# A change to a kernel

A Trainium2 kernel in raw Bass. Each change is traced through the code before it is run; then its result is given, and at the end why.

## The inputs

From the reference program:

~~~python
D_MODEL = 1024
BATCH = 1
SEQ = 128
DEPTH = 2
DEC_BATCH = 1
DEC_SEQ = 512
PAST_LEN = 128
GRID_W = 64
BLOCK = 128
A_HEADS = 8
A_KV_HEADS = 2
A_HEAD_DIM = 64
WINDOW = 128
B_HEADS = 4
B_DK = 128
B_DV = 128
CHUNK = 64
SHORT_CONV = 3
C_HEADS = 8
C_Q_LORA = 384
C_KV_LORA = 256
C_NOPE = 128
C_ROPE = 64
C_V = 128
D_FF = 2816
FFN_CONV = 3
ROPE_BASE = 10000.0
EPS = 1e-6
N_MOD = 6
A_Q = A_HEADS * A_HEAD_DIM
A_KV = A_KV_HEADS * A_HEAD_DIM
B_QK = B_HEADS * B_DK
B_VW = B_HEADS * B_DV
B_CONV_CH = 2 * B_QK + B_VW
EVEN_IN = A_Q + 2 * A_KV + B_CONV_CH + B_VW + 4 * B_HEADS
EVEN_OUT = A_Q + B_VW
ODD_IN = C_Q_LORA + C_KV_LORA + C_ROPE
kernel_name = "hybrid_diffusion_prefix_trunk_step"
~~~

The reference program's inputs, by name, type and shape:

~~~text
x_prompt: float32 [1, 128, 1024]
x_sample: float32 [1, 512, 1024]
cache_attn_k: float32 [1, 1, 128, 2, 64]
cache_attn_v: float32 [1, 1, 128, 2, 64]
state_delta_fwd: float32 [1, 1, 4, 128, 128]
state_delta_bwd: float32 [1, 1, 4, 128, 128]
cache_mla_ckv: float32 [1, 1, 128, 256]
cache_mla_kpe: float32 [1, 1, 128, 64]
c: float32 [1, 1024]
c_ctx: float32 [1024]
w_mod: float32 [2, 1024, 6144]
b_mod: float32 [2, 6144]
norm_pre: float32 [2, 2, 1024]
norm_post: float32 [2, 2, 1024]
ffn_w_up: float32 [2, 1024, 5632]
ffn_conv: float32 [2, 3, 5632]
ffn_w_down: float32 [2, 2816, 1024]
ev_w_in: float32 [1, 1024, 2832]
ev_conv: float32 [1, 3, 1536]
ev_a_log: float32 [1, 2, 4]
ev_dt_bias: float32 [1, 2, 4]
ev_sink: float32 [1, 8]
ev_out_norm: float32 [1, 128]
ev_w_out: float32 [1, 1024, 1024]
od_w_in: float32 [1, 1024, 704]
od_q_norm: float32 [1, 384]
od_kv_norm: float32 [1, 256]
od_w_q_up: float32 [1, 384, 1536]
od_w_kv_up: float32 [1, 256, 2048]
od_w_out: float32 [1, 1024, 1024]
~~~

## The kernel

This version passes the check below. Parts that the changes do not touch are left out, as marked.

~~~python
from contextlib import ExitStack
import numpy as np
import concourse.bass as bass
from concourse import mybir
ALU = mybir.AluOpType
ACT = mybir.ActivationFunctionType
AX_X = mybir.AxisListType.X
F32 = mybir.dt.float32
F32R = mybir.dt.float32r
P = 128
D = 1024
KD = D // P
PROMPT, SAMPLE, PAST = 128, 512, 128
P0, S0 = 1, 130
TW = 644
HW = TW // 2
CONDS = ((0, P0, P0 + PROMPT), (1, S0, S0 + SAMPLE))
TILES = [P0] + [S0 + P * t for t in range(SAMPLE // P)]
NT = len(TILES)
GRID_W = 64
A_HEADS, A_HD = 8, 64
A_Q, A_KV = 512, 128
B_HEADS = 4
C_HEADS, C_Q, C_KV, C_NOPE, C_ROPE, C_V = 8, 384, 256, 128, 64, 128
D_FF = 2816
FCH = D_FF // P
FH = FCH // 2
EPS = 1e-6
BIG = 1e30
LEVELS = 7
KMAX = FH
V_C, V_PRE, V_POST, V_ECONV, V_QN, V_KVN, V_ON = 0, 16, 48, 80, 116, 119, 121
# ... lines 33 to 40 stand in the diff
    row, col = i[:, None], i[None, :]
    out = np.zeros((P, N_CONST, P), np.float32)
    out[:, C_ID] = row == col
# ... lines 44 to 52 left out
    ang = np.concatenate([(t // GRID_W).astype(np.float32)[:, None] * inv,
                          (t % GRID_W).astype(np.float32)[:, None] * inv], axis=-1)
    cos, sin = np.cos(ang), np.sin(ang)
# ... lines 56 to 65 stand in the diff
        out[:, C_LEVEL + lv] = -low.astype(np.float32)
        out[:, C_LEVEL + LEVELS + lv] = -low.T.astype(np.float32)
# ... lines 68 to 79 left out
def build(nc, a, outs):
# ... lines 81 to 90 left out
    def S(name):
        if name not in sems:
            sems[name] = stack.enter_context(nc.semaphore(name))
        return sems[name]
# ... lines 95 to 99 left out
        before = NORMS[:[name for name, _, _ in NORMS].index(tag)]
# ... lines 101 to 110 left out
    def both(kind, c, n):
        return S(kind), 2 * n - 1 + c
# ... lines 113 to 116 left out
    def region(n):
        o = at[0]
        at[0] += al(n)
        return o
    def place(name, shape, off, dt=F32):
        return nc.alloc_sbuf_tensor_at(name, [P] + shape, dt, offset=BASE + 4 * off)
    R_X = region(KD * TW)
    R_H = region(2 * KD * TW)
    R_G = region(2 * al(FH * TW))
    R_F = region(KD * TW)
    R_RAW = region(2 * KMAX * P)
# ... lines 128 to 134 stand in the diff
    R_SC = region(48)
    R_T = region(6 * al(TW))
# ... lines 137 to 141 left out
    Gl = place("g_lo", [FH, TW], R_G + al(FH * TW), F32R)
    F = place("f_t", [KD, TW], R_F)
    RAW = [place(f"w_raw{s}", [KMAX, P], R_RAW + s * KMAX * P) for s in range(2)]
# ... lines 145 to 151 stand in the diff
    PG = [[place(f"post_gain{l}{i}", [16], R_MOD + 256 + 16 * (2 * l + i)) for i in range(2)] for l in range(2)]
    EPSC = place("eps", [8], R_EPS)
# ... lines 154 to 158 left out
    TN = [tslot("scaled0", 4), tslot("scaled1", 5)]
    U = [tslot("u0", 0), tslot("u1", 1)]
# ... lines 161 to 167 stand in the diff
    SCE = place("silu_e", [16], R_SC + 16)
    SCR = place("silu_r", [16], R_SC + 32)
    QA = place("qa_ka_va", [6, TW], R_G)
    QKV = place("qkv_b", [12, TW], R_G + 6 * TW)
    SG = place("silu_gate", [4, TW], R_G + 18 * TW)
    AB = tslot("ab_rows", 4)
    KTOK = place("k_tok", [NT, 4, P], R_F)
# ... lines 175 to 185 left out
    BETA = gate("beta", NT * 8)
    GC = gate("decay_sum", NT * 8)
    GT = gate("decay_total", NT * 8)
    EB = gate("beta_decay", NT * 8)
    EK = gate("key_decay", NT * 8)
    DTB = gate("dt_bias_b", 8)
    EAL = gate("neg_exp_a_log", 8)
    ELC = [gate(f"tile_decay{c}", 4) for c in range(2)]
    def hslot(name, i, dt=F32):
        return place(name, [4, P], R_H + 512 * i, dt)
# ... lines 196 to 213 stand in the diff
    ASM = place("attn_small", [256], R_T + 3072)
    OA = [place(f"o_attn{s}", [512], R_F + 512 * s) for s in range(2)]
    KW = PAST + TW
    AKT = [place(f"k_attn{g}", [KW], R_F + 1024 + g * al(KW)) for g in range(2)]
# ... lines 218 to 228 left out
    CQ = gslot("cq", [3, TW])
    CKV = gslot("ckv", [2, KW])
# ... lines 231 to 234 left out
    KPT = gslot("kpe_two", [KW])
# ... lines 236 to 244 left out
    CSM = place("c_small", [256], R_T + 2560)
    ROT = place("rotated", [512], R_T + 2816)
    PS = stack.enter_context(nc.psum_tensor("ps", [P, 8 * 512], F32))
    def bank(b, n=512, p=P):
        return PS[0:p, b * 512:b * 512 + n]
# ... lines 250 to 253 left out
    def const(c, n=1):
        return CT[:, c, :] if n == 1 else CT[:, c:c + n, :]
    IDENT, ONES = const(C_ID), const(C_ONES)
# ... lines 257 to 278 left out
    def tile_of(r, c):
        return 0 if r == NT - 1 else (1 + r if c == 0 else NT - 1 - r)
    ATT = list(range(1, NT)) + [0]
    def att_local(t):
        return (128, 256) if t == 0 else (128 if t == 1 else 0, 384 if t == NT - 1 else 512)
    def att_tiles(t):
# ... lines 285 to 290 stand in the diff
        return m[:, j, :] if isinstance(j, int) else m[:, bass.ds(j, 1), :].rearrange("p o c -> p (o c)")
    def vcol(base, j):
        return VC[:, base + j:base + j + 1] if isinstance(j, int) else VC[:, bass.ds(j + base, 1)]
    def q4(ap):
        return ap.rearrange("p (h c) -> p h c", c=P)
# ... lines 296 to 299 left out
    def att_copy_a(act, u):
        t, h = ALLU[u]
        c0, c1 = att_local(t)
# ... lines 303 to 312 left out
    with stack:
        block = stack.enter_context(nc.Block())
        @block.sync
        def _(sp):
# ... lines 317 to 319 left out
            def load(n, src, slot=None, k=None):
# ... lines 321 to 323 left out
                sp.dma_start(RAW[slot][:, 0:k, 0:src.shape[-1]], src).then_inc(w_landed[slot], 16)
            def load_two(n, srcs):
                raw_free(n)
                for r in range(2):
# ... lines 328 to 334 stand in the diff
            rows(VR[0], V_POST, a["norm_post"].rearrange("l i (k p) -> (l i k) p", p=P))
# ... lines 336 to 343 left out
            rows(VR[3], 8, a["b_mod"].rearrange("l (m p) -> (l m) p", p=P))
# ... lines 345 to 365 stand in the diff
            for c, name in enumerate(("state_delta_fwd", "state_delta_bwd")):
                sp.dma_start(ST[c][:, :, :], a[name][0, 0].rearrange("h k v -> k h v")).then_inc(S("side_landed"), 16)
            sp.wait_ge(S("l2_done"), 8)
# ... lines 369 to 377 left out
            sp.dma_start(AV[:, NT, :], a["cache_attn_v"][0, 0].rearrange("t g d -> t (g d)")).then_inc(S("side_landed"), 16)
            sp.dma_start(SNK[:, :], a["ev_sink"].broadcast_to([P, 8])).then_inc(S("side_landed"), 16)
            sp.wait_ge(S("k_out_rows"), 1)
# ... lines 381 to 386 stand in the diff
                for half in range(2):
                    n0, j0 = N0_FFN[l] + half * (2 * FH + KD), half * FH
# ... lines 389 to 423 left out
            for t in range(NT):
                sp.wait_ge(S("y_rows_a"), t + 1)
                sp.wait_ge(S("y_rows_v"), t + 1)
                dst = y_prompt[0] if t == 0 else y_sample[0, (t - 1) * P:t * P, :]
# ... lines 428 to 430 left out
        def _(pool):
# ... lines 432 to 437 left out
            def zero_gaps(sem, *matrices):
                for x in matrices:
                    pool.memset(x[:, :, 0:1], 0.0)
                    pool.memset(x[:, :, P0 + PROMPT:S0], 0.0)
                    last = pool.memset(x[:, :, S0 + SAMPLE:TW], 0.0)
# ... lines 443 to 448 stand in the diff
            for n in range(N0_EVEN_IN, N0_EVEN_IN + 23):
                lo(n + 2)
                if n == 2:
                    pool.wait_ge(S("x_turned"), 2 * NT)
                    pool.memset(QKV[:, :, 0:1], 0.0)
# ... lines 454 to 470 stand in the diff
            for n in range(N0_EVEN_OUT, N0_EVEN_OUT + 8):
                lo(n + 2)
            def ffn(l):
# ... lines 474 to 480 left out
                for half in range(2):
                    n0 = N0_FFN[l] + half * (2 * FH + KD)
                    c0 = FH * (2 * l + half)
# ... lines 484 to 504 left out
        def _(act):
# ... lines 506 to 524 left out
            def pre_norm(tag, l, i, ready):
                squares(tag, lambda k: X[:, k, :], ready, KD)
                rstd(tag, D)
                for k in range(KD):
                    for q, c0, c1 in CONDS:
                        act.wait_ge(*of("scaled", tag, 2 * k + q + 1))
                        col = 2 * (3 * i * 8 + k) + q
# ... lines 532 to 538 left out
            act.activation(SCE[:, :], VC[:, 0:16], ACT.Exp, scale=-1.0).then_inc(S("exp_c"), 1)
            for t in range(NT):
# ... lines 541 to 548 stand in the diff
            act.wait_ge(S("eps_set"), 1)
# ... lines 550 to 600 left out
            for t in range(NT):
                act.wait_ge(S("kv_turned"), 2 * t + 1)
                act.activation(KTOK[:, t, :, :], bank(4 + 2 * (t % 2)).rearrange("p (h c) -> p h c", c=P), ACT.Copy
                               ).then_inc(S("k_tok"), 1)
# ... lines 605 to 640 stand in the diff
                act.wait_ge(S("od_gaps"), 1)
# ... lines 642 to 803 left out
        def _(dve):
            steps = {}
            def step(ins, signal="dve_step"):
                steps[signal] = steps.get(signal, 0) + 1
                ins.then_inc(S(signal), 1)
                dve.wait_ge(S(signal), steps[signal])
# ... lines 810 to 836 left out
            def post_norm(tag, l, i):
                sums(tag, KD)
                dve.wait_ge(*of("rstd", tag, 1))
                for k in range(KD + 1):
                    if k < KD:
                        for q, c0, c1 in CONDS:
                            if k >= 2:
                                dve.wait_ge(*of("x", tag, 2 * (k - 2) + q + 1))
                            dve.scalar_tensor_tensor(TN[k % 2][:, c0:c1], F[:, k, c0:c1],
                                                     PG[l][i][:, 2 * k + q:2 * k + q + 1], RST[:, c0:c1],
                                                     ALU.mult, ALU.mult).then_inc(S("norm_delta"), 1)
                    if k >= 1:
                        for q, c0, c1 in CONDS:
# ... lines 850 to 870 stand in the diff
            dve.wait_ge(S("vec_turned"), 4)
            dve.tensor_copy(VC[:, 0:122], bank(4, 122)).then_inc(S("vec_cols"), 1)
            dve.tensor_copy(VC[:, 128:488], PS[:, 4 * 512 + 128:4 * 512 + 488]).then_inc(S("vec_cols"), 1)
# ... lines 874 to 876 left out
            dve.tensor_tensor(SCX[:, :], SCR[:, :], VC[:, 0:16], ALU.mult).then_inc(S("silu_c"), 1)
            for t in range(NT):
# ... lines 879 to 887 stand in the diff
                dve.wait_ge(*evacuated(6 + c))
                dve.scalar_tensor_tensor(y[:, 1:643], u[:, 0:642], VC[:, V_ECONV + c:V_ECONV + c + 1], y[:, 1:643],
                                         ALU.mult, ALU.add).then_inc(S("e_conv"), 1)
# ... lines 891 to 914 left out
                dve.tensor_copy(VTOK[:, t, :, :], q4(bank(5 + 2 * (t % 2)))).then_inc(S("v_tok"), 1)
            dve.wait_ge(S("decay_cols"), 1)
            for d in range(2):
                dve.tensor_copy(gates(GC)[:, :, d, :], PS[:, 20 * d:20 * d + 20].rearrange("p (t h) -> p t h", h=4))
            step(dve.tensor_copy(GT[:, :], PS[:, 40:80]))
# ... lines 920 to 989 stand in the diff
                    dve.wait_ge(*both("os_done", c, r + 1))
# ... lines 991 to 997 left out
                        dve.tensor_copy(ST[c][:, :, :], q4(bank(4 * c + 2))).then_inc(S("state_done"), 1)
                    dst = OD[:, :, T0:T0 + P]
                    first = r < 2 or (r == NT - 1 and c == 0)
# ... lines 1001 to 1056 left out
            for u, (t, h) in enumerate(ALLU):
                s = u % 2
                c0, c1 = att_local(t)
# ... lines 1060 to 1069 left out
                if h == 4 and t != ATT[0]:
                    att_lo(ATT.index(t) - 1)
# ... lines 1072 to 1077 stand in the diff
                    dve.tensor_copy(halves(F[:, m, :]), pair(2 * ((n0 + m) % 2))).then_inc(evac_v, 1)
            def ffn(l):
                for half in range(2):
                    n0 = N0_FFN[l] + half * (2 * FH + KD)
                    c0 = FH * (2 * l + half)
                    v0 = V_FCONV + 3 * l * 2 * FCH + half * FH
# ... lines 1084 to 1181 left out
        def _(pe):
# ... lines 1183 to 1206 left out
            def norm_stat(tag):
                pe.wait_ge(*of("sum", tag, CHUNKS[tag]))
# ... lines 1209 to 1226 stand in the diff
                turn(PS[:, 4 * 512 + 128 * b:4 * 512 + 128 * b + n], VR[b][0:n, :], n).then_inc(S("vec_turned"), 1)
            pe.wait_ge(S("x_landed"), 16 * NT)
            for t in range(NT):
                for part, sem in ((0, "x_evac_a"), (1, "x_evac_v")):
                    if t:
                        pe.wait_ge(S(sem), t)
                    for k in range(4):
# ... lines 1234 to 1245 stand in the diff
                proj(n, H)
# ... lines 1247 to 1254 stand in the diff
            pe.wait_ge(*of("ln", "l2", 8))
            for t in range(NT):
                turn(PS[:, 6 * 512 + 16 * t:6 * 512 + 16 * t + 16], AB[0:16, TILES[t]:TILES[t] + P], 16).then_inc(S("ab_turned"), 1)
# ... lines 1258 to 1260 left out
                for kind, sem in ((1, "k_tok"), (2, "v_tok")):
# ... lines 1262 to 1269 left out
            pe.matmul(PS[:, 20:40], const(C_TRIL), gates(G)[:, :, 1, :], start=True, stop=True)
            pe.matmul(PS[:, 40:80], ONES, G[:, :], start=True, stop=True).then_inc(S("decay_cols"), 1)
# ... lines 1272 to 1278 stand in the diff
            for r in range(NT):
                n0 = LEVELS * r
                for c in range(2):
                    t = tile_of(r, c)
                    T0 = TILES[t]
# ... lines 1284 to 1286 left out
                    for h in range(4):
                        g0 = 8 * t + 4 * c + h
# ... lines 1289 to 1345 stand in the diff
                        pe.wait_ge(*both("w_written", c, r + 1))
# ... lines 1347 to 1349 left out
                for c in range(2):
# ... lines 1351 to 1356 stand in the diff
                        pe.matmul(hb(4 * c + 1, h), VB[c][:, h, :], DQ[c][:, h, :], start=(r == NT - 1), stop=True)
# ... lines 1358 to 1418 left out
            for u in range(len(ALLU) + 2):
# ... lines 1420 to 1423 left out
                if u >= 2:
# ... lines 1425 to 1430 stand in the diff
            pe.wait_ge(S("on_lo"), 1)
# ... lines 1432 to 1434 left out
            def ffn(l, tag):
# ... lines 1436 to 1438 left out
                for half in range(2):
                    n0 = N0_FFN[l] + half * (2 * FH + KD)
# ... lines 1441 to 1572 left out
def kernel(**inputs):
# ... lines 1574 to 1578 left out
    ins = {name: nc.dram_tensor(f"in_{name}", v.shape, mybir.dt.from_np(v.dtype), kind="ExternalInput").ap()
# ... lines 1580 to 1584 left out
~~~

## The check

Each version is built for the chip and then run in the instruction-level simulator with its race detector on. The run must end, and the outputs must be finite and agree with the reference within bounds. A version can fail by a data race, a semaphore race, a deadlock, NaN or inf, wrong values, a read of memory that it has not written, or a refusal by the build. The simulator fills memory that was never written with NaN and refuses most reads of bytes that still belong to an earlier tile. The race detector takes semaphore waits and drains, with what follows from them, as order. Queue order serves between TensorE's matmuls and transposes, except in the row-tile case below; on another engine it does not order a compute instruction's write after an earlier compute instruction's read, whatever the distance. It also counts as data races, when nothing orders them, two engines on one PSUM bank and 32-partition quadrant, reads included; two matmuls from different row tiles of one tiling mode into one bank and quadrant; and two Pool instructions in which different Q7 cores both read or both write the same 16 partitions, the cores being counted from each operand's start partition. A wait on an engine's compute instruction covers its earlier compute instructions. Most reads of SBUF or PSUM bytes last written under another tensor's name are refused, padding included.

## Change 1, to the kernel above

~~~diff
--- before.py
+++ after.py
@@ -33,8 +33,7 @@
 V_FCONV, V_BMOD = 128, 392
 (C_ID, C_ONES, C_SWAP, C_TRIU, C_TRIL) = range(5)
 C_AMASK, C_COS, C_SIN = 5, 9, 13
-C_BL, C_BU, C_NBL, C_NBU = 17, 18, 19, 20
-C_LEVEL = 21
+C_LEVEL = 17
 N_CONST = C_LEVEL + 2 * LEVELS
 def shape_constants():
     i = np.arange(P)
@@ -56,10 +55,6 @@
     sign = np.where((i // 32) % 2 == 0, -1.0, 1.0).astype(np.float32)
     out[:, C_COS:C_COS + 4] = cos[:, i % 32].T.reshape(P, 4, P)
     out[:, C_SIN:C_SIN + 4] = (sin[:, i % 32].T * sign[:, None]).reshape(P, 4, P)
-    out[:, C_BL] = np.where(row > col, 0.0, BIG)
-    out[:, C_BU] = np.where(row < col, 0.0, BIG)
-    out[:, C_NBL] = np.where(row >= col, 0.0, -BIG)
-    out[:, C_NBU] = np.where(row <= col, 0.0, -BIG)
     for lv in range(LEVELS):
         s = 1 << lv
         low = ((row // s) % 2 == 1) & (col // s == row // s - 1)
@@ -128,7 +123,6 @@
     R_W = region(4 * KMAX * P)
     R_CONST = region(17 * P)
     R_DC = region((N_CONST - 17) * P)
-    R_I4 = region(4 * P)
     R_VC = region(512)
     R_MOD = region(2 * 96 + 4 * 16 + 4 * 16)
     R_EPS = region(8)
@@ -145,7 +139,6 @@
     WH = [place(f"w_hi{s}", [KMAX, P], R_W + s * KMAX * P, F32R) for s in range(2)]
     WL = [place(f"w_lo{s}", [KMAX, P], R_W + (2 + s) * KMAX * P, F32R) for s in range(2)]
     CT = place("consts", [N_CONST, P], R_CONST)
-    I4 = place("ident_r", [4, P], R_I4, F32R)
     VC = place("vec_cols", [512], R_VC)
     MOD = [place(f"mod{l}", [96], R_MOD + 96 * l) for l in range(2)]
     PA = [[place(f"pre_gain{l}{i}", [16], R_MOD + 192 + 16 * (2 * l + i)) for i in range(2)] for l in range(2)]
@@ -161,7 +154,7 @@
     Y = [tslot("conv0", 2), tslot("conv1", 3)]
     SILU_A = tslot("silu_a", 4)
     GP = tslot("gated", 5)
-    MW = [place(f"w_mod_raw{s}", [KD, P], R_F + s * KD * P) for s in range(4)]
+    MWS = [place("w_shift", [KD, D], R_H), place("w_scale", [KD, D], R_G + NT * D)]
     XR = [place(f"x_rows{t}", [D], R_G + D * t) for t in range(NT)]
     VR = [place(f"vec_rows{b}", [P], R_T + P * b) for b in range(4)]
     SCX = place("silu_c", [16], R_SC)
@@ -196,18 +189,18 @@
     DA = [hslot(f"d_a{c}", 9 * c + 0) for c in range(2)]
     DQ = [hslot(f"d_qk{c}", 9 * c + 1) for c in range(2)]
     QG = [hslot(f"q_decay{c}", 9 * c + 2) for c in range(2)]
-    BS = [hslot(f"level_b{c}", 9 * c + 3, F32R) for c in range(2)]
-    KBE = [hslot(f"k_beta_decay{c}", 9 * c + 3) for c in range(2)]
-    ZS = [hslot(f"level_z{c}", 9 * c + 4, F32R) for c in range(2)]
-    VB = [hslot(f"v_beta{c}", 9 * c + 4) for c in range(2)]
-    TS = [hslot(f"t_inv{c}", 9 * c + 5, F32R) for c in range(2)]
+    BS = [[hslot(f"level_b{c}{x}", 9 * c + (3, 7)[x]) for x in range(2)] for c in range(2)]
+    VB = [hslot(f"v_beta{c}", 9 * c + 3) for c in range(2)]
+    KBE = [hslot(f"k_beta_decay{c}", 9 * c + 7) for c in range(2)]
+    ZS = [hslot(f"level_z{c}", 9 * c + 4) for c in range(2)]
+    TS = [hslot(f"t_inv{c}", 9 * c + 5) for c in range(2)]
     UU = [hslot(f"u_tok{c}", 9 * c + 5) for c in range(2)]
-    RS = [hslot(f"r_inv{c}", 9 * c + 6, F32R) for c in range(2)]
+    RS = [hslot(f"r_inv{c}", 9 * c + 6) for c in range(2)]
     WT = [hslot(f"w_t{c}", 9 * c + 6) for c in range(2)]
-    RF = [hslot(f"r_fine{c}", 9 * c + 7) for c in range(2)]
     KL = [hslot(f"k_state{c}", 9 * c + 8) for c in range(2)]
     ST = [hslot(f"state{c}", 18 + c) for c in range(2)]
     OD = place("o_delta", [4, TW], R_G + 14 * TW)
+    MW = [place(f"w_mod_raw{s}", [KD, P], R_G + 6 * TW + s * KD * P) for s in range(4)]
     SM = [place(f"scores{s}", [512], R_T + 512 * s) for s in range(2)]
     PR = [place(f"probs{s}", [512], R_T + 1024 + 512 * s) for s in range(2)]
     PT = [place(f"probs_t{s}", [512], R_T + 2048 + 512 * s) for s in range(2)]
@@ -285,6 +278,15 @@
         if t == 0:
             return [(128, 0)]
         return ([(0, t - 1)] if t > 1 else []) + [(128, t), (256, NT)] + ([(384, t + 1)] if t < NT - 1 else [])
+    def cols(m, s, odd):
+        return m[:, :, :].rearrange("p h (b two s) -> p (h b) two s", two=2, s=s)[:, :, odd, :]
+    def cols1(m, h, s, odd):
+        return m[:, h, :].rearrange("p (b two s) -> p b two s", two=2, s=s)[:, :, odd, :]
+    def compact(b, s, h=None):
+        ap = bank(b, 256) if h is None else PS[:, b * 512 + 64 * h:b * 512 + 64 * h + 64]
+        return ap.rearrange("p (b s) -> p b s", s=s)
+    def per_head(m, g0):
+        return m[:, g0:g0 + 4].unsqueeze(2).broadcast_to([P, 4, P])
     ALLU = [(t, h) for t in ATT for h in range(A_HEADS)]
     ODDU = [(h, t) for h in range(C_HEADS) for t in ATT]
     def row(m, j):
@@ -328,7 +330,8 @@
                     sp.dma_start(RAW[n % 2][:, 0:BL[n][1], 64 * r:64 * r + 64], srcs[r]).then_inc(w_landed[n % 2], 16)
             def rows(dst, r0, src):
                 sp.dma_start(dst[r0:r0 + src.shape[0], :], src).then_inc(S("vec_landed"), 16)
-            sp.dma_start(CT[:, :, :], a["consts"].rearrange("p (c n) -> p c n", n=P)).then_inc(S("consts_landed"), 16)
+            consts = a["consts"].rearrange("p (c n) -> p c n", n=P)
+            sp.dma_start(CT[:, 0:C_LEVEL, :], consts[:, 0:C_LEVEL, :]).then_inc(S("consts_landed"), 16)
             rows(VR[0], V_C, a["c_ctx"].rearrange("(k p) -> k p", p=P))
             rows(VR[0], V_C + 8, a["c"].rearrange("b (k p) -> (b k) p", p=P))
             rows(VR[0], V_PRE, a["norm_pre"].rearrange("l i (k p) -> (l i k) p", p=P))
@@ -345,21 +348,18 @@
             for t in range(NT):
                 src = a["x_prompt"][0] if t == 0 else a["x_sample"][0, (t - 1) * P:t * P, :]
                 sp.dma_start(XR[t][:, :], src).then_inc(S("x_landed"), 16)
-            for l in range(2):
-                wm = a["w_mod"][l].rearrange("(k p) m -> p k m", p=P)
-                for s in range(4):
-                    if l:
-                        sp.wait_ge(S("mod_block_done"), 48 * l + s - 3)
-                    sp.dma_start(MW[s][:, :, :], wm[:, :, P * s:P * s + P]).then_inc(S(f"mod_landed{s}"), 16)
-                with sp.Fori(1, 12) as i:
-                    for s in range(4):
-                        sp.wait_ge(S("mod_block_done"), 4 * i + (48 * l + s - 3))
-                        sp.dma_start(MW[s][:, :, :], wm[:, :, bass.ds(i * 512 + P * s, P)]).then_inc(S(f"mod_landed{s}"), 16)
+            wm = [a["w_mod"][l].rearrange("(k p) m -> p k m", p=P) for l in range(2)]
+            for part in range(2):
+                for q in range(2):
+                    m0 = part * D + q * D // 2
+                    sp.dma_start(MWS[part][:, :, q * D // 2:(q + 1) * D // 2], wm[0][:, :, m0:m0 + D // 2]
+                                 ).then_inc(S("mod_first_landed"), 16)
             for c in range(4):
                 load_two(c, [ein_v[:, :, 64 * h:64 * h + 64] for h in (c, c + 4)])
             for c in range(4, 22):
                 load(c, ein_v[:, :, c * P:(c + 1) * P])
             load(22, ein_v[:, :, 22 * P:22 * P + 16])
+            sp.dma_start(CT[:, C_LEVEL:, :], consts[:, C_LEVEL:, :]).then_inc(S("consts_landed"), 16)
             for m in range(2):
                 load(N0_EVEN_OUT + m, eout_v[:, :, m * P:(m + 1) * P])
             sp.wait_ge(proj_done, N0_EVEN_IN + 23)
@@ -381,6 +381,18 @@
             sp.dma_start(new_k[0, 0].rearrange("t g d -> t (g d)"), AKO[:, :]).then_inc(S("out_written"), 16)
             sp.wait_ge(S("v_rows"), 1)
             sp.dma_start(new_v[0, 0].rearrange("t g d -> t (g d)"), AV[:, 0, :]).then_inc(S("out_written"), 16)
+            for l, first, count in ((0, 16, 8), (1, 0, 12)):
+                done = 16 + 32 * l
+                for s in range(4):
+                    if l:
+                        sp.wait_ge(S("mod_block_done"), done + s - 3)
+                    m0 = (first + s) * P
+                    sp.dma_start(MW[s][:, :, :], wm[l][:, :, m0:m0 + P]).then_inc(S(f"mod_landed{s}"), 16)
+                with sp.Fori(1, count) as i:
+                    for s in range(4):
+                        sp.wait_ge(S("mod_block_done"), 4 * i + (done + s - 3))
+                        sp.dma_start(MW[s][:, :, :], wm[l][:, :, bass.ds(i * 4 * P + (first + s) * P, P)]
+                                     ).then_inc(S(f"mod_landed{s}"), 16)
             for m in range(2, 8):
                 load(N0_EVEN_OUT + m, eout_v[:, :, m * P:(m + 1) * P])
             def ffn_loads(l):
@@ -443,6 +455,7 @@
                 last.then_inc(sem, 1)
             H2 = (Hh[:, :, :].bitcast(F32), Hl[:, :, :].bitcast(F32))
             pool.memset(EPSC[:, :], EPS).then_inc(S("eps_set"), 1)
+            pool.wait_ge(S("mod_block_done"), 16)
             zero_gaps(S("gap_zeroed_e"), *H2)
             lo(0)
             lo(1)
@@ -454,17 +467,41 @@
                     pool.memset(QKV[:, :, TW - 1:TW], 0.0).then_inc(S("qkv_edges"), 1)
             pool.wait_ge(S("kv_turned"), 2 * NT)
             zero_gaps(S("od_gaps"), OD[:, :, :])
+            pool.wait_ge(S("consts_landed"), 32)
             for r in range(NT):
-                for lv in range(LEVELS):
+                def level(lv):
                     for c in range(2):
                         if lv == 0:
                             pool.wait_ge(*both("a_ready", c, r + 1))
                             if r > 0:
+                                pool.wait_ge(*both("os_done", c, r))
+                        elif lv == 1:
+                            if r > 0:
                                 pool.wait_ge(*both("uw_done", c, r))
                         else:
-                            pool.wait_ge(*both("z_done", c, LEVELS * r + lv))
+                            pool.wait_ge(*both("z_done", c, LEVELS * r + lv - 1))
                         mask = CT[:, C_LEVEL + LEVELS * c + lv:C_LEVEL + LEVELS * c + lv + 1, :].broadcast_to([P, 4, P])
-                        pool.tensor_tensor(BS[c][:, :, :], DA[c][:, :, :], mask, ALU.mult).then_inc(S("level_ready"), 1)
+                        pool.tensor_tensor(BS[c][lv % 2][:, :, :], DA[c][:, :, :], mask, ALU.mult).then_inc(S("level_ready"), 1)
+                level(0)
+                level(1)
+                for c in range(2):
+                    mask = CT[:, (C_TRIU, C_TRIL)[c]:(C_TRIU, C_TRIL)[c] + 1, :].broadcast_to([P, 4, P])
+                    pool.tensor_tensor(DQ[c][:, :, :], DQ[c][:, :, :], mask, ALU.mult).then_inc(S("decay_masked"), 1)
+                level(2)
+                if r == 0:
+                    pool.wait_ge(S("k_tok"), NT)
+                    pool.wait_ge(S("gates_ready"), 1)
+                for c in range(2):
+                    t = tile_of(r, c)
+                    pool.tensor_tensor(KL[c][:, :, :], KTOK[:, t, :, :], per_head(EK, 8 * t + 4 * c), ALU.mult
+                                       ).then_inc(S("kl_ready"), 1)
+                for lv in range(3, LEVELS):
+                    level(lv)
+                for c in range(2):
+                    t = tile_of(r, c)
+                    pool.wait_ge(*both("z_done", c, LEVELS * r + LEVELS - 1))
+                    pool.tensor_tensor(KBE[c][:, :, :], KTOK[:, t, :, :], per_head(EB, 8 * t + 4 * c), ALU.mult
+                                       ).then_inc(S("kb_ready"), 1)
             for c in range(2):
                 pool.wait_ge(*both("o_done", c, NT))
             zero_gaps(S("o_attn_gaps"), *(x[:, 0:4, :] for x in H2))
@@ -541,8 +578,6 @@
                 act.wait_ge(S("x_turned"), 2 * t + 1)
                 act.activation(X[:, 0:4, TILES[t]:TILES[t] + P], bank(6).rearrange("p (k c) -> p k c", c=P),
                                ACT.Copy).then_inc(S("x_evac_a"), 1)
-            for q in range(4):
-                act.activation(I4[:, q, :], IDENT, ACT.Copy).then_inc(S("ident_r"), 1)
             act.wait_ge(S("mod_ready"), 1)
             act.wait_ge(S("x_evac_a"), NT)
             act.wait_ge(S("x_evac_v"), NT)
@@ -605,36 +640,31 @@
             act.wait_ge(S("decay_sums"), 1)
             act.activation(EB[:, :], GC[:, :], ACT.Exp).then_inc(S("gate_exp"), 1)
             act.activation(EK[:, :], GT[:, :], ACT.Exp).then_inc(S("gate_exp"), 1)
+            act.wait_ge(S("v_tok"), NT)
+            act.wait_ge(S("gates_ready"), 1)
             for r in range(NT):
                 for c in range(2):
-                    t = tile_of(r, c)
-                    act.wait_ge(S("d_args"), 4 * r + 2 * c + 2)
+                    act.wait_ge(*both("d_args", c, r + 1))
+                    act.activation(DQ[c][:, :, :], DQ[c][:, :, :], ACT.Abs).then_inc(S("d_abs"), 1)
                     if r > 0:
                         act.wait_ge(*both("os_done", c, r))
                     act.activation(QG[c][:, :, :], q4(bank(4 * c + 2)), ACT.Exp).then_inc(S("eg"), 1)
-                    act.activation(DA[c][:, :, :], DA[c][:, :, :], ACT.Exp, scale=-1.0).then_inc(S("d_exp"), 1)
-                    act.activation(DQ[c][:, :, :], DQ[c][:, :, :], ACT.Exp).then_inc(S("d_exp"), 1)
-                for lv in range(LEVELS):
-                    n = LEVELS * r + lv
+                    act.wait_ge(*both("d_abs", c, r + 1))
+                    act.activation(DQ[c][:, :, :], DQ[c][:, :, :], ACT.Exp, scale=-1.0).then_inc(S("d_exp"), 1)
+                for lv in range(1, LEVELS):
                     for c in range(2):
-                        act.wait_ge(*both("z_done", c, n + 1))
+                        act.wait_ge(*both("z_done", c, LEVELS * r + lv + 1))
                         act.activation(ZS[c][:, :, :], q4(bank(4 * c)), ACT.Copy).then_inc(S("z_written"), 1)
-                    for c in range(2):
-                        act.wait_ge(*both("tr_done", c, n + 1))
-                        act.activation(TS[c][:, :, :], q4(bank(4 * c + 2)), ACT.Copy).then_inc(S("t_written"), 1)
                 for c in range(2):
                     t = tile_of(r, c)
                     g0 = 8 * t + 4 * c
-                    act.wait_ge(*both("e_written", c, r + 1))
-                    for h in range(4):
-                        act.activation(KBE[c][:, h, :], KTOK[:, t, h, :], ACT.Copy, scale=EB[:, g0 + h:g0 + h + 1])
-                    act.wait_ge(*both("re_done", c, r + 1))
                     for h in range(4):
                         last = act.activation(VB[c][:, h, :], VTOK[:, t, h, :], ACT.Copy, scale=BETA[:, g0 + h:g0 + h + 1])
-                    last.then_inc(S("vk_scaled"), 1)
-                for c in range(2):
-                    act.wait_ge(*both("uw_done", c, r + 1))
-                    act.activation(UU[c][:, :, :], q4(bank(4 * c + 2)), ACT.Copy).then_inc(S("u_written"), 1)
+                    last.then_inc(S("vb_ready"), 1)
+                if r < NT - 1:
+                    for c in range(2):
+                        act.wait_ge(*both("uw_done", c, r + 1))
+                        act.activation(UU[c][:, :, :], q4(bank(4 * c + 2)), ACT.Copy).then_inc(S("u_written"), 1)
             def on_square(h):
                 for c in range(2):
                     act.wait_ge(*both("o_done", c, NT))
@@ -850,21 +880,19 @@
                             dve.wait_ge(*of("delta", tag, 2 * (k - 1) + q + 1))
                             dve.tensor_tensor(X[:, k - 1, c0:c1], X[:, k - 1, c0:c1], TN[(k - 1) % 2][:, c0:c1], ALU.add
                                               ).then_inc(S("norm_x"), 1)
-            def mod_columns(l):
-                dve.wait_ge(S("mod_block_done"), 48 * (l + 1))
-                step(dve.tensor_tensor(MOD[l][:, :].rearrange("p (m q) -> p m q", q=2),
-                                       bank(5, 96).rearrange("p (m q) -> p m q", q=2),
-                                       VC[:, V_BMOD + 48 * l:V_BMOD + 48 * (l + 1)].unsqueeze(2).broadcast_to([P, 48, 2]),
+            def mod_columns(l, m0, m1, b, c0):
+                step(dve.tensor_tensor(MOD[l][:, 2 * m0:2 * m1].rearrange("p (m q) -> p m q", q=2),
+                                       PS[:, b * 512 + c0:b * 512 + c0 + 2 * (m1 - m0)].rearrange("p (m q) -> p m q", q=2),
+                                       VC[:, V_BMOD + 48 * l + m0:V_BMOD + 48 * l + m1].unsqueeze(2).broadcast_to([P, m1 - m0, 2]),
                                        ALU.add))
-                for i in range(2):
-                    for dst, vec, part, op in ((PA, V_PRE, 1, ALU.add), (PG, V_POST, 2, ALU.mult)):
-                        m0 = 2 * 8 * (3 * i + part)
-                        v0 = vec + (2 * l + i) * 8
-                        step(dve.scalar_tensor_tensor(
-                            dst[l][i][:, :].rearrange("p (k q) -> p k q", q=2),
-                            MOD[l][:, m0:m0 + 16].rearrange("p (k q) -> p k q", q=2), 1.0,
-                            VC[:, v0:v0 + 8].unsqueeze(2).broadcast_to([P, 8, 2]), op, ALU.mult),
-                            "mod_ready" if (i, part) == (1, 2) else "dve_step")
+            def gains(l, i, part, signal="dve_step"):
+                dst, vec, op = ((PA, V_PRE, ALU.add), (PG, V_POST, ALU.mult))[part - 1]
+                m0 = 2 * 8 * (3 * i + part)
+                v0 = vec + (2 * l + i) * 8
+                step(dve.scalar_tensor_tensor(
+                    dst[l][i][:, :].rearrange("p (k q) -> p k q", q=2),
+                    MOD[l][:, m0:m0 + 16].rearrange("p (k q) -> p k q", q=2), 1.0,
+                    VC[:, v0:v0 + 8].unsqueeze(2).broadcast_to([P, 8, 2]), op, ALU.mult), signal)
             dve.memset(X[:, :, 0:1], 0.0)
             dve.memset(X[:, :, P0 + PROMPT:S0], 0.0)
             dve.memset(X[:, :, S0 + SAMPLE:TW], 0.0)
@@ -879,9 +907,10 @@
                 dve.wait_ge(S("x_turned"), 2 * t + 2)
                 dve.tensor_copy(X[:, 4:8, TILES[t]:TILES[t] + P], q4(bank(7))).then_inc(S("x_evac_v"), 1)
             dve.wait_ge(S("eps_set"), 1)
-            mod_columns(0)
+            dve.wait_ge(S("mod_block_done"), 16)
+            mod_columns(0, 0, 16, 5, 0)
+            gains(0, 0, 1, "mod_ready")
             pre_norm("pre00", 0, 0)
-            mod_columns(1)
             for c in range(12):
                 y, u = Y[c % 2], U[c % 2]
                 dve.wait_ge(S("e_u"), c + 1)
@@ -920,70 +949,66 @@
             step(dve.tensor_tensor(GT[:, :], GT[:, :], GC[:, :], ALU.subtract), "decay_sums")
             dve.wait_ge(S("gate_exp"), 2)
             step(dve.tensor_tensor(EB[:, :], EB[:, :], BETA[:, :], ALU.mult), "gates_ready")
+            ident4 = CT[:, C_ID:C_ID + 1, :].broadcast_to([P, 4, P])
             for r in range(NT):
-                n0 = LEVELS * r
+                n0, t0 = LEVELS * r, (LEVELS - 1) * r
                 for c in range(2):
-                    t = tile_of(r, c)
-                    g0 = 8 * t + 4 * c
+                    g0 = 8 * tile_of(r, c) + 4 * c
                     dve.wait_ge(*both("gc_row", c, r + 1))
                     if r > 0:
                         dve.wait_ge(*both("os_done", c, r))
-                    for dst, op, m in ((DA, ALU.max, (C_BL, C_BU)[c]), (DQ, ALU.min, (C_NBU, C_NBL)[c])):
-                        for h in range(4):
-                            last = dve.scalar_tensor_tensor(dst[c][:, h, :], PS[:, (4 * c + 2) * 512 + P * h:(4 * c + 2) * 512 + P * h + P],
-                                                            GC[:, g0 + h:g0 + h + 1], const(m), ALU.subtract, op)
-                        last.then_inc(S("d_args"), 1)
+                    dve.tensor_tensor(DQ[c][:, :, :], q4(bank(4 * c + 2)), per_head(GC, g0), ALU.subtract).then_inc(S("d_args"), 1)
                 for c in range(2):
-                    t = tile_of(r, c)
-                    g0 = 8 * t + 4 * c
-                    dve.wait_ge(S("d_exp"), 4 * r + 2 * c + 1)
-                    dve.wait_ge(*both("kq_done", c, r + 1))
+                    g0 = 8 * tile_of(r, c) + 4 * c
+                    dve.wait_ge(*both("d_exp", c, r + 1))
+                    dve.wait_ge(*both("kk_done", c, r + 1))
+                    if r > 0:
+                        dve.wait_ge(*both("level_ready", c, n0))
                     for h in range(4):
                         last = dve.scalar_tensor_tensor(DA[c][:, h, :], PS[:, 4 * c * 512 + P * h:4 * c * 512 + P * h + P],
-                                                        BETA[:, g0 + h:g0 + h + 1], DA[c][:, h, :], ALU.mult, ALU.mult)
+                                                        BETA[:, g0 + h:g0 + h + 1], DQ[c][:, h, :], ALU.mult, ALU.mult)
                     last.then_inc(S("a_ready"), 1)
                 for c in range(2):
-                    t = tile_of(r, c)
-                    g0 = 8 * t + 4 * c
-                    T0 = TILES[t]
-                    dve.wait_ge(S("d_exp"), 4 * r + 2 * c + 2)
-                    dve.tensor_tensor(DQ[c][:, :, :], q4(bank(4 * c + 1)), DQ[c][:, :, :], ALU.mult).then_inc(S("qk_ready"), 1)
-                    dve.wait_ge(*both("eg", c, r + 1))
-                    col = P - 1 if c == 0 else 0
-                    if r > 0:
-                        dve.wait_ge(*both("state_done", c, r))
-                    step(dve.tensor_copy(ELC[c][:, :].unsqueeze(2), QG[c][:, :, col:col + 1]))
-                    dve.tensor_tensor(QG[c][:, :, :], QG[c][:, :, :], QKV[:, 0:4, T0:T0 + P], ALU.mult).then_inc(S("q_ready"), 1)
-                    for h in range(4):
-                        last = dve.tensor_scalar(KL[c][:, h, :], KTOK[:, t, h, :], EK[:, g0 + h:g0 + h + 1], None, ALU.mult)
-                    last.then_inc(S("kl_ready"), 1)
-                for lv in range(LEVELS):
+                    dve.wait_ge(*both("level_ready", c, n0 + 1))
+                    dve.tensor_tensor(TS[c][:, :, :], BS[c][0][:, :, :], ident4, ALU.add).then_inc(S("t_written"), 1)
+                    dve.wait_ge(*both("z_done", c, n0 + 1))
+                    dve.tensor_tensor(RS[c][:, :, :], q4(bank(4 * c)), ident4, ALU.add).then_inc(S("r_written"), 1)
+                for lv in range(1, LEVELS):
+                    s = 1 << lv
                     for c in range(2):
-                        dve.wait_ge(*both("tr_done", c, n0 + lv + 1))
-                        dve.tensor_copy(RS[c][:, :, :], q4(bank(4 * c + 3))).then_inc(S("r_written"), 1)
-                for c in range(2):
-                    dve.wait_ge(*both("r_written", c, n0 + LEVELS))
-                    dve.tensor_tensor(KBE[c][:, :, :], I4[:, :, :].bitcast(F32), RS[c][:, :, :].bitcast(F32), ALU.subtract
-                                      ).then_inc(S("i_minus_r"), 1)
-                for c in range(2):
-                    dve.wait_ge(*both("i_minus_r", c, r + 1))
-                    dve.wait_ge(*both("ar_done", c, r + 1))
-                    dve.tensor_tensor(ZS[c][:, :, :], KBE[c][:, :, :], q4(bank(4 * c)), ALU.subtract).then_inc(S("e_written"), 1)
-                for c in range(2):
-                    dve.wait_ge(*both("re_done", c, r + 1))
-                    dve.tensor_tensor(RF[c][:, :, :], RS[c][:, :, :].bitcast(F32), q4(bank(4 * c + 1)), ALU.add
-                                      ).then_inc(S("r_fine"), 1)
+                        dve.wait_ge(*both("tr_done", c, t0 + lv))
+                        dve.wait_ge(*both("r_written", c, n0 + lv))
+                        dve.tensor_tensor(cols(RS[c], s, 1 - c), cols(RS[c], s, 1 - c), compact(4 * c + 3, s), ALU.add
+                                          ).then_inc(S("r_written"), 1)
+                        if lv < LEVELS - 1:
+                            dve.wait_ge(*both("t_written", c, t0 + lv))
+                            dve.tensor_tensor(cols(TS[c], s, c), cols(TS[c], s, c), compact(4 * c + 2, s), ALU.add
+                                              ).then_inc(S("t_written"), 1)
+                    if lv == 1:
+                        for c in range(2):
+                            T0 = TILES[tile_of(r, c)]
+                            dve.wait_ge(*both("decay_masked", c, r + 1))
+                            dve.wait_ge(*both("kq_done", c, r + 1))
+                            dve.tensor_tensor(DQ[c][:, :, :], q4(bank(4 * c + 1)), DQ[c][:, :, :], ALU.mult
+                                              ).then_inc(S("qk_ready"), 1)
+                            dve.wait_ge(*both("eg", c, r + 1))
+                            col = P - 1 if c == 0 else 0
+                            if r > 0:
+                                dve.wait_ge(*both("state_done", c, r))
+                            step(dve.tensor_copy(ELC[c][:, :].unsqueeze(2), QG[c][:, :, col:col + 1]))
+                            dve.tensor_tensor(QG[c][:, :, :], QG[c][:, :, :], QKV[:, 0:4, T0:T0 + P], ALU.mult
+                                              ).then_inc(S("q_ready"), 1)
                 for c in range(2):
                     dve.wait_ge(*both("uw_done", c, r + 1))
-                    dve.wait_ge(*both("r_fine", c, r + 1))
-                    dve.tensor_copy(WT[c][:, :, :], q4(bank(4 * c + 3))).then_inc(S("w_written"), 1)
+                    if r < NT - 1:
+                        dve.tensor_copy(WT[c][:, :, :], q4(bank(4 * c + 3))).then_inc(S("w_written"), 1)
                 for c in range(2):
-                    dve.wait_ge(*both("u_written", c, r + 1))
                     if r < NT - 1:
                         dve.wait_ge(*both("ws_done", c, r + 1))
+                        dve.wait_ge(*both("u_written", c, r + 1))
                         dve.tensor_tensor(VB[c][:, :, :], UU[c][:, :, :], q4(bank(4 * c)), ALU.subtract).then_inc(S("v_new"), 1)
                     else:
-                        dve.tensor_copy(VB[c][:, :, :], UU[c][:, :, :]).then_inc(S("v_new"), 1)
+                        dve.tensor_copy(VB[c][:, :, :], q4(bank(4 * c + 2))).then_inc(S("v_new"), 1)
                 for c in range(2):
                     t = tile_of(r, c)
                     T0 = TILES[t]
@@ -1072,6 +1097,14 @@
             att_scale(len(ALLU) - 2)
             att_scale(len(ALLU) - 1)
             att_lo(NT - 1)
+            dve.wait_ge(S("mod_block_done"), 96)
+            mod_columns(0, 16, 48, 7, 0)
+            mod_columns(1, 0, 48, 7, 64)
+            for l in range(2):
+                for i in range(2):
+                    if (l, i) != (0, 0):
+                        gains(l, i, 1)
+                    gains(l, i, 2)
             def out_evac(n0):
                 for m in range(8):
                     dve.wait_ge(proj_done, n0 + m + 1)
@@ -1209,18 +1242,10 @@
                 stat(S("norm_stat"), ACC)
             def turn(out, src, rows=P):
                 return pe.transpose(out, src, IDENT[0:rows, 0:rows])
-            def mods(l):
-                if l:
-                    pe.wait_ge(S("mod_ready"), l)
-                else:
-                    pe.wait_ge(S("silu_c"), 1)
-                with pe.Fori(0, 12) as i:
-                    for s in range(4):
-                        pe.wait_ge(S(f"mod_landed{s}"), 16 * i + (192 * l + 16))
-                        for k in range(KD):
-                            last = pe.matmul(PS[:, bass.ds(i * 8 + (5 * 512 + 2 * s), 2)], MW[s][:, k, :], SCX[:, k:16:8],
-                                             start=(k == 0), stop=(k == KD - 1))
-                        last.then_inc(S("mod_block_done"), 1)
+            def mod_block(w, c, out):
+                for k in range(KD):
+                    last = pe.matmul(PS[:, out:out + 2], w[:, k, c:c + P], SCX[:, k:16:8], start=(k == 0), stop=(k == KD - 1))
+                last.then_inc(S("mod_block_done"), 1)
             pe.wait_ge(S("consts_landed"), 16)
             pe.wait_ge(S("vec_landed"), 16 * 12)
             for b, n in enumerate((122, 128, 128, 104)):
@@ -1234,12 +1259,14 @@
                         last = turn(PS[:, (6 + part) * 512 + P * k:(6 + part) * 512 + P * k + P],
                                     XR[t][:, (4 * part + k) * P:(4 * part + k + 1) * P])
                     last.then_inc(S("x_turned"), 1)
-            mods(0)
+            pe.wait_ge(S("silu_c"), 1)
+            pe.wait_ge(S("mod_first_landed"), 64)
+            for j in range(16):
+                mod_block(MWS[j // 8], P * (j % 8), 5 * 512 + 2 * j)
             H = (Hh, Hl)
             pe.wait_ge(S("mod_ready"), 1)
             norm_stat("pre00")
             pe.wait_ge(*of("rstd", "pre00", 1))
-            mods(1)
             pe.wait_ge(S("gap_zeroed_e"), 1)
             pe.wait_ge(*of("hl", "pre00", 2 * KD))
             for n in range(23):
@@ -1247,8 +1274,6 @@
             for c in range(8):
                 if c >= 2:
                     pe.wait_ge(*of("ln", "l2", c - 1))
-                elif c == 0:
-                    pe.wait_ge(S("mod_ready"), 2)
                 pe.wait_ge(*of("sq", "l2", c + 1))
                 stat(S("norm_stat"), SQ[c % 2], 4 + 2 * (c % 2))
             pe.wait_ge(*evacuated(22))
@@ -1272,7 +1297,6 @@
             pe.wait_ge(S("gates_ready"), 1)
             pe.wait_ge(S("k_tok"), NT)
             pe.wait_ge(S("v_tok"), NT)
-            pe.wait_ge(S("ident_r"), 4)
             pe.wait_ge(S("side_landed"), 64)
             def hb(b, h):
                 return PS[:, b * 512 + P * h:b * 512 + P * h + P]
@@ -1289,57 +1313,52 @@
                         last = pe.matmul(hb(4 * c + 2, h), G[:, g0:g0 + 1].broadcast_to([P, P]),
                                          const((C_TRIU, C_TRIL)[c]), start=True, stop=True)
                     last.then_inc(S("gc_row"), 1)
+                for c in range(2):
+                    T0 = TILES[tile_of(r, c)]
                     for h in range(4):
                         kt = QKV[:, 4 + h, T0:T0 + P]
-                        pe.matmul(hb(4 * c, h), kt, kt, start=True, stop=True)
+                        last = pe.matmul(hb(4 * c, h), kt, kt, start=True, stop=True)
+                    last.then_inc(S("kk_done"), 1)
+                for c in range(2):
+                    T0 = TILES[tile_of(r, c)]
                     for h in range(4):
                         last = pe.matmul(hb(4 * c + 1, h), QKV[:, 4 + h, T0:T0 + P], QKV[:, h, T0:T0 + P], start=True, stop=True)
                     last.then_inc(S("kq_done"), 1)
+                t0 = (LEVELS - 1) * r
                 for lv in range(LEVELS):
-                    n = n0 + lv
+                    n, s = n0 + lv, 1 << lv
                     for c in range(2):
                         pe.wait_ge(*both("level_ready", c, n + 1))
-                        if lv == 0:
+                        if lv > 0:
+                            pe.wait_ge(*both("r_written", c, n))
+                        if lv > 1:
+                            pe.wait_ge(*both("z_written", c, t0 + lv - 1))
+                        for h in range(4):
+                            last = pe.matmul(hb(4 * c, h), BS[c][lv % 2][:, h, :], IDENT if lv == 0 else RS[c][:, h, :],
+                                             start=True, stop=True)
+                        last.then_inc(S("z_done"), 1)
+                    if lv == 0:
+                        continue
+                    for c in range(2):
+                        pe.wait_ge(*both("z_written", c, t0 + lv))
+                        pe.wait_ge(*both("t_written", c, t0 + lv))
+                        if lv == 1:
                             pe.wait_ge(*both("eg", c, r + 1))
-                            for b in (2, 3):
-                                pe.matmul(bank(4 * c + b), I4[:, 0, :], I4[:, :, :].rearrange("p q c -> p (q c)"), start=True,
-                                          stop=False, skip_group_check=True)
-                        else:
-                            pe.wait_ge(*both("r_written", c, n))
-                            pe.wait_ge(*both("z_written", c, n))
                         for h in range(4):
-                            rs = I4[:, h, :] if lv == 0 else RS[c][:, h, :]
-                            last = pe.matmul(hb(4 * c, h), BS[c][:, h, :], rs, start=True, stop=True)
-                        last.then_inc(S("z_done"), 1)
-                    for c in range(2):
-                        pe.wait_ge(*both("z_written", c, n + 1))
-                        if lv > 0:
-                            pe.wait_ge(*both("t_written", c, n))
-                        for h in range(4):
-                            ts = I4[:, h, :] if lv == 0 else TS[c][:, h, :]
-                            pe.matmul(hb(4 * c + 2, h), ZS[c][:, h, :], ts, start=False, stop=(lv == LEVELS - 1),
-                                      skip_group_check=True)
-                            last = pe.matmul(hb(4 * c + 3, h), ts, ZS[c][:, h, :], start=False, stop=(lv == LEVELS - 1),
-                                             skip_group_check=True)
+                            last = pe.matmul(compact(4 * c + 3, s, h), TS[c][:, h, :], cols1(ZS[c], h, s, 1 - c), start=True, stop=True)
+                        if lv < LEVELS - 1:
+                            for h in range(4):
+                                last = pe.matmul(compact(4 * c + 2, s, h), ZS[c][:, h, :], cols1(TS[c], h, s, c), start=True, stop=True)
                         last.then_inc(S("tr_done"), 1)
                 for c in range(2):
                     pe.wait_ge(*both("r_written", c, n0 + LEVELS))
+                    pe.wait_ge(*both("kb_ready", c, r + 1))
+                    if r < NT - 1:
+                        for h in range(4):
+                            pe.matmul(hb(4 * c + 3, h), KBE[c][:, h, :], RS[c][:, h, :], start=True, stop=True)
+                    pe.wait_ge(*both("vb_ready", c, r + 1))
                     for h in range(4):
-                        last = pe.matmul(hb(4 * c, h), DA[c][:, h, :], RS[c][:, h, :].bitcast(F32), start=True, stop=True)
-                    last.then_inc(S("ar_done"), 1)
-                for c in range(2):
-                    pe.wait_ge(*both("e_written", c, r + 1))
-                    pe.wait_ge(*both("t_written", c, n0 + LEVELS))
-                    pe.wait_ge(*both("qk_ready", c, r + 1))
-                    for h in range(4):
-                        last = pe.matmul(hb(4 * c + 1, h), TS[c][:, h, :], ZS[c][:, h, :], start=True, stop=True)
-                    last.then_inc(S("re_done"), 1)
-                for c in range(2):
-                    pe.wait_ge(*both("r_fine", c, r + 1))
-                    pe.wait_ge(*both("vk_scaled", c, r + 1))
-                    for h in range(4):
-                        pe.matmul(hb(4 * c + 2, h), RF[c][:, h, :], VB[c][:, h, :], start=True, stop=True)
-                        last = pe.matmul(hb(4 * c + 3, h), KBE[c][:, h, :], RF[c][:, h, :], start=True, stop=True)
+                        last = pe.matmul(hb(4 * c + 2, h), RS[c][:, h, :], VB[c][:, h, :], start=True, stop=True)
                     last.then_inc(S("uw_done"), 1)
                 if r < NT - 1:
                     for c in range(2):
@@ -1351,6 +1370,7 @@
                     pe.wait_ge(*both("v_new", c, r + 1))
                     pe.wait_ge(*both("q_ready", c, r + 1))
                     pe.wait_ge(*both("kl_ready", c, r + 1))
+                    pe.wait_ge(*both("qk_ready", c, r + 1))
                     for h in range(4):
                         if r < NT - 1:
                             pe.matmul(hb(4 * c + 1, h), ST[c][:, h, :], QG[c][:, h, :], start=True, stop=False)
@@ -1425,6 +1445,9 @@
                     att_values(u - 2)
                 if u % 8 == 3 and u > 8:
                     att_out(u // 8 - 1)
+                for j in range(2 * u, min(2 * u + 2, 80)):
+                    pe.wait_ge(S(f"mod_landed{j % 4}"), 16 * (j // 4 + 1))
+                    mod_block(MW[j % 4], 0, 7 * 512 + 2 * j)
             att_out(NT - 1)
             pe.wait_ge(S("oa_hi"), NT)
             pe.wait_ge(S("oa_lo"), NT)
~~~

### Trace

1. The hunks in order:
 - Constants: `C_LEVEL` goes from 21 to 17, the four BIG masks go, and `N_CONST` = 31. `R_I4` and `I4` go.
 - `MWS` is placed in R_H and in R_G + NT*D. `MW` moves from R_F to R_G + 6*TW.
 - Delta slots: `BS[c][x]` in slots 3 and 7, `VB` in 3, `KBE` in 7, `ZS` in 4, `TS`/`UU` in 5, `RS`/`WT` in 6.
 - Helpers `cols`, `compact` and `per_head` are added.
 - SP: the constants load is split, the first 16 mod blocks load early, and the other 80 load after `v_rows`.
 - Pool: two-slot levels, DQ masking, KL and KBE.
 - ACT: Abs/Exp on DQ, ZS copies, VB, UU.
 - DVE: mod pieces, then delta with half-width RS/TS updates, then late mods from bank 7.
 - PE: `mod_block`, kk/kq split, half-width T/R products, 80 mod blocks inside attention.

2. Constants space. CT is 31*P long; `R_CONST` holds 17*P and `R_DC` (31-17)*P = 14*P right after it, so CT fits. What else is placed in `R_DC` is left out.

3. Can PE's `consts_landed` 16 be met by parts of both DMAs? The second is issued after `load(22`, whose raw slot needs `lo(20)` and so an earlier projection, which PE runs after its wait on 16. The first DMA is complete by then; Pool waits 32. No mixed count reaches either wait.

4. MWS. 8*1024 = 8192 floats at R_H, of 10304. The second ends at 5120+8192 = 13312, of 14176 in R_G; XR ends at 5120. Who overwrites them early? Pool's gaps in H come after `pool.wait_ge(S("mod_block_done"), 16)`, and its QKV edges are later still. DVE waits for 16 as well, and ACT waits `mod_ready`. PE reads after `mod_first_landed` 64 = 4 DMAs. Ordered.

5. Later mod counts. For l=0, `done` = 16 and 8 trips of 4 give 32 blocks; slot 0 at i=1 waits 4+16-3 = 17, the count after j=0. For l=1, s=0 waits 45, the count after j=28; i=1 waits 49, after j=32. PE runs j = 2u, 2u+1 up to u=39, which is 80. DVE waits 16+80 = 96 and reads 64 columns from 0 and 96 from 64, matching 2j. Whether attention uses bank 7, and what `v_rows` follows, stand in omitted lines.

6. Delta, first phase, r=0. DVE writes DQ from bank 4c+2 (`d_args`); ACT waits for it before Abs and before reading that bank into QG, so the two readers of the bank are ordered. DVE waits `d_exp` and `kk_done` and writes DA (`a_ready`). Pool's in-place DQ mask follows its `a_ready` waits in `level(0)`, so it follows both ACT's Exp and DVE's read. DVE's qk product waits `decay_masked`.

7. Level counts. z_done per c is 7 a round, t_written 6 (one at level 0, then 1 to 5), z_written 6, r_written 7, tr_done 6. PE at lv=1 waits `r_written` n0+1, so bank 4c is free of DVE's level-0 read; at lv=2 it waits `z_written` t0+1. At lv=6 tr waits `t_written` t0+6, the level-5 update. These counts agree.

8. The new double buffer: who reads `BS[c][0]` at level 0? PE reads it in z: `BS[c][lv % 2][:, h, :], IDENT if lv == 0`. DVE reads it too: `dve.wait_ge(*both("level_ready", c, n0 + 1))`, then `dve.tensor_tensor(TS[c][:, :, :], BS[c][0][:, :, :], ident4, ALU.add).then_inc(S("t_written"), 1)`.

9. Who overwrites those bytes? `level(2)` has lv % 2 = 0 and writes `BS[c][0]` again. Its wait is `both("z_done", c, LEVELS * r + lv - 1)`: for r=0, n=1, that is count 1 for c=0 and 2 for c=1, the level-0 z products. Does z_done 1 imply that DVE's TS read is over? PE's level-0 z waits `level_ready` alone, since `r_written` is waited only for lv > 0. DVE's TS read and PE's z both follow level_ready and are independent of each other.

10. Does Pool pick up another wait between `level(0)` and `level(2)`? `level(1)` waits nothing at r=0 and `uw_done` of the previous round at r>0. The two DQ masks have no wait. `k_tok` and `gates_ready` come after `level(2)`, and precede the TS read anyway. `t_written` is waited by PE's tr at lv=1 and by DVE, but the level-0 z_done precedes that tr on PE. So nothing brings DVE's read of `BS[c][0]` before Pool's write: an SBUF write after read across two engines, for both c and each round. The elapsed time of Pool's four operations in between is not order to the detector.

11. Does a later level share the fault? For lv=3, slot 7 was read by z at level 1 only, and the wait is z_done 7r+2, which is that product; levels 4 to 6 are alike. VB over slot 3 follows z_done 7r+7, and KBE over slot 7 follows the same count. WT over RS and UU over TS follow `uw_done`. DA's rewrite waits `level_ready` n0, all the prior levels.

12. Other places. TS's and RS's in-place updates wait their own previous signal, so the unsafe DVE read after write is covered. Pool touches SBUF only. Late `gains` run through `step`, and ACT reads MOD after DVE's `scaled`.

13. Forecast. The unordered pair in steps 8 to 10 exists on every schedule, whatever the finishing times; values would probably stay right, since Pool is several operations behind. The omitted bank-7 and `R_DC` lines are lesser doubts. A data race on `BS[c][0]`, DVE's read for TS against Pool's level-2 write, is expected in the first delta round.

Verdict before the run: it fails with a data race (chance of passing: 9 in 100).

### Result

The version failed with a data race.

~~~text
RaceCondition: Single-core race (core 0)
WRITE(level_b00_125) without proper synchronization with prior op READ(level_b00_125) which is DVE instruction #123, but this WRITE is only synchronized with DVE instructions through #122.
Prior Instruction I-3988 : DVE TensorTensor wait:S[level_ready]>=1 out=[dt.float32@t_inv0_135_set:[[512, 128], [1, 512]]] in=[dt.float32@level_b00_125_set:[[512, 128], [1, 512]], dt.float32@consts_61_set:[[3968, 128], [0, 4], [1, 128]]] op=AluOpType.add  update:S[t_written]++1
Current Instruction I-801 :  PL TensorTensor wait:S[z_done]>=1 out=[dt.float32@level_b00_125_set:[[512, 128], [1, 512]]] in=[dt.float32@d_a0_119_set:[[512, 128], [1, 512]], dt.float32@consts_61_set+2432:[[3968, 128], [0, 4], [1, 128]]] op=AluOpType.mult  update:S[level_ready]++1
~~~

## Trying a fix

Steps 8 to 10 found this: DVE #123, I-3988, reads `level_b00` for `t_inv0`; Pool I-801, `level(2)`, overwrites it behind `z_done` 1 alone. Pool must also wait for `t_written` of level 0, count `(LEVELS - 1) * r + 1`, for each c; only level 0 has that DVE reader.

~~~diff
--- before.py
+++ after.py
@@ -481,4 +481,6 @@
                         else:
                             pool.wait_ge(*both("z_done", c, LEVELS * r + lv - 1))
+                            if lv == 2:
+                                pool.wait_ge(*both("t_written", c, (LEVELS - 1) * r + 1))
                         mask = CT[:, C_LEVEL + LEVELS * c + lv:C_LEVEL + LEVELS * c + lv + 1, :].broadcast_to([P, 4, P])
                         pool.tensor_tensor(BS[c][lv % 2][:, :, :], DA[c][:, :, :], mask, ALU.mult).then_inc(S("level_ready"), 1)
~~~

`t_written` rises six times per c in a round, so the new targets are 6r+1 in `both` terms, 1 and 2 at r=0. DVE's sum needs only `level(0)`, and c=1's follows PE products that need no level 2, so no cycle arises. Later increments follow the counted ones on DVE. The risk is a second fault the first one hid: bank 7 in attention, the `MW` region, or a left-out wait in later rounds. Chance of passing: 77 in 100.

The patched version passed the check.

The pass confirms that Pool's level-2 write of `BS[c][0]` now follows DVE's read, and that no second fault showed in the simulator; the patched version was not run on a chip. It cures the fault without surplus order, giving up only Pool's start of `level(2)` before DVE's sum. Waiting for the level-1 `z_done` would also serve, since PE's product there waits `r_written`, but it would also hold Pool for that product, which the race does not call for.

## Why change 1 failed

The deciding rule, from the check's text, is that a compute instruction's write must be ordered after every earlier read of the same bytes, by waits or drains and what follows from them; queue order serves between TensorE's matmuls and transposes, except between different row tiles of one tiling mode into one bank and quadrant, and on another engine it does not order a compute instruction's write after an earlier compute instruction's read. Before the change PE alone read `BS[c]`, so `z_done` was enough. The Trainium skill's architecture overview calls unsynchronized concurrent access to the same memory a real hazard. A chip could build TS from level-2 data if DVE lagged, although the Pool operations in between may hide it.

The trace in hindsight. Steps 8 to 10 decided it, and they hold: they separate the two readers of the slot and show that the wait covers PE's alone. The counts recheck: 7 `z_done`, 6 `t_written`, 6 `z_written`, 7 `r_written` and 6 `tr_done` per c and round; mod waits 17, 45 and 49, total 96.

Step 3 rested on the left-out `raw_free` and `lo`; step 5 named its left-out bank-7 and `v_rows` lines, and step 2 its left-out users of `R_DC`. The patched version leaves all of these as they were, so its pass settles those doubts for the simulator. Step 11 gives one count wrongly: Pool's `KBE` write does not follow `z_done` 7r+7 but waits `both("z_done", c, LEVELS * r + LEVELS - 1)`, count 7r+6. That is the level-5 product, the last reader of slot 7, so the step's conclusion stands, and the pass agrees with it.

To carry over. When a buffer is doubled so that a producer can run ahead, list every reader of each slot: a wait on one engine's product covers another engine's read only if that product is itself ordered after the read; otherwise something else must order the write after it.
